# A change to a kernel

A Trainium2 kernel in Tile. Each change is traced through the code before it is run; then its result is given, and at the end why.

## The inputs

From the reference program:

~~~python
D_MODEL = 2048
BATCH = 1
SEQ = 512
DEPTH = 1
GRID_W = 64
CTX_LEN = 256
HEAD_DIM = 128
GDN_HEADS = 8
ATTN_HEADS = 8
KV_HEADS = 2
GQA_GROUP = ATTN_HEADS // KV_HEADS
GDN_WIDTH = GDN_HEADS * HEAD_DIM
ATTN_WIDTH = ATTN_HEADS * HEAD_DIM
KV_WIDTH = KV_HEADS * HEAD_DIM
MIX_WIDTH = GDN_WIDTH + ATTN_WIDTH
IN_COLS = 3 * GDN_WIDTH + GDN_WIDTH + 4 * GDN_HEADS + ATTN_WIDTH + 2 * KV_WIDTH + ATTN_WIDTH
CONV_K = 5
CHUNK = 64
Q_BLOCK = 128
ROPE_THETA = 10000.0
ROPE_HALF = HEAD_DIM // 4
EPS = 1e-6
kernel_name = 'hymba_style_gdn_gqa_diffusion_block'
_drawn_inputs = setup_inputs
def setup_inputs(seed: int = 0) -> dict:
    key = jax.random.key(seed)
    ks = jax.random.split(key, 16)
    nrm = jax.random.normal
    dt = jnp.exp(jax.random.uniform(ks[10], (DEPTH, 2, GDN_HEADS), minval=np.log(1e-3), maxval=np.log(1e-1)))
    return {
        'x': nrm(ks[0], (BATCH, SEQ, D_MODEL), jnp.float32),
        'c': nrm(ks[1], (BATCH, D_MODEL), jnp.float32),
        'ctx': nrm(ks[2], (BATCH, CTX_LEN, D_MODEL), jnp.float32),
        'c_ctx': nrm(ks[3], (D_MODEL,), jnp.float32),
        'w_ada': nrm(ks[4], (DEPTH, D_MODEL, 3 * D_MODEL), jnp.float32) * D_MODEL ** -0.5,
        'b_ada': nrm(ks[5], (DEPTH, 3 * D_MODEL), jnp.float32) * 0.02,
        'norm_w': 1.0 + 0.02 * nrm(ks[6], (DEPTH, D_MODEL), jnp.float32),
        'w_in': nrm(ks[7], (DEPTH, D_MODEL, IN_COLS), jnp.float32) * D_MODEL ** -0.5,
        'conv_w': nrm(ks[8], (DEPTH, CONV_K, 3 * GDN_WIDTH), jnp.float32) * CONV_K ** -0.5,
        'a_log': jnp.log(jax.random.uniform(ks[9], (DEPTH, 2, GDN_HEADS), minval=1.0, maxval=16.0)),
        'dt_bias': dt + jnp.log(-jnp.expm1(-dt)),
        'gdn_norm_w': 1.0 + 0.02 * nrm(ks[11], (DEPTH, HEAD_DIM), jnp.float32),
        'q_norm_w': 1.0 + 0.02 * nrm(ks[12], (DEPTH, HEAD_DIM), jnp.float32),
        'k_norm_w': 1.0 + 0.02 * nrm(ks[13], (DEPTH, HEAD_DIM), jnp.float32),
        'w_out': nrm(ks[14], (DEPTH, MIX_WIDTH, D_MODEL), jnp.float32) * MIX_WIDTH ** -0.5,
        'final_norm_w': 1.0 + 0.02 * nrm(ks[15], (D_MODEL,), jnp.float32),
    }
def setup_inputs(seed=0):
    import zlib
    import numpy as np
    out = dict(_drawn_inputs(seed))
    spreads = {}
    factors = {'b_ada': 3.036,
     'norm_w': 6.168,
     'gdn_norm_w': 8.0,
     'q_norm_w': 8.0,
     'k_norm_w': 8.0,
     'final_norm_w': 2.754}
    for name, (base, spread) in spreads.items():
        noise = np.random.default_rng([zlib.crc32(name.encode()), seed]).standard_normal(out[name].shape)
        drawn = base * np.exp(spread * noise) if base else spread * noise
        out[name] = __import__('jax').numpy.asarray(drawn.astype(out[name].dtype))
    for name, factor in factors.items():
        out[name] = (out[name] * factor).astype(out[name].dtype)
    return out
~~~

## The kernel

This version passes the check below. Parts that the changes do not touch are left out, as marked.

~~~python
from contextlib import ExitStack
import numpy as np
import concourse.bass as bass
import concourse.tile as tile
from concourse import mybir
F32 = mybir.dt.float32
F32R = mybir.dt.float32r
AF = mybir.ActivationFunctionType
ALU = mybir.AluOpType
AX = mybir.AxisListType
PS = bass.MemoryType.PSUM
DR = bass.MemoryType.DRAM
D = 2048
KT = D // 128
CA_BUFS = 1
FS, FV, FQ, FR = 4, 3, 1, 2
GB = 4
NZA = 5
SEQ = 512
CTX = 256
NTOK = SEQ + CTX
NH = 8
EPS = 1e-6
# ... lines 24 to 26 left out
def shape_constants():
# ... lines 28 to 37 left out
    t0, t1 = blocks(le, ge), blocks(ge, le)
    eye = np.eye(128, dtype=np.float32)
    s0, s1 = t1 - eye, t0 - eye
    ones = np.ones((128, 128), np.float32)
    q = np.arange(128)[:, None] % 32
    m16 = ((q < 16) & (np.arange(32)[None, :] >= 16)).astype(np.float32)
    cmain = np.concatenate([eye, ones, m0, m1, m16], 1).astype(np.float32)
# ... lines 45 to 53 left out
    ss = np.stack([-sin, sin], 2).reshape(SEQ, 128)
# ... lines 55 to 57 left out
def build(tc, a):
    nc = tc.nc
    V, S, G, T, SY = nc.vector, nc.scalar, nc.gpsimd, nc.tensor, nc.sync
# ... lines 61 to 63 left out
    def pool(name, bufs=1, **kw):
        return es.enter_context(tc.tile_pool(name=name, bufs=bufs, **kw))
    dram = pool("dram", 1, space=DR)
    cst = pool("cst", 1)
    wp = pool("wp", 1)
    PP = pool("psl", 2, space=PS)
# ... lines 70 to 72 left out
    NG = KT // 2
# ... lines 74 to 76 left out
    hh = (hhL, hhC)
    xts, hls = {}, {}
# ... lines 79 to 82 left out
    def hl(m, k):
        return hls[m, k // 2][:, k % 2]
    def hpass(k, hi, lo):
        return (hi, [t[:, k] for t in hh]), (hi, [hl(m, k) for m in range(2)]), (lo, [t[:, k] for t in hh])
    cmain = cst.tile([128, 416], F32, name="cmain")
    SY.dma_start(cmain, a["cmain"])
    ident, ones = cmain[:, 0:128], cmain[:, 128:256]
# ... lines 90 to 94 left out
    for p_ in (0.5, -0.5):
        expo[p_] = cst.tile([128, 8], F32, name=f"expo{int(p_ * 2) + 1}")
# ... lines 97 to 102 left out
    def split(raw, nm, lo_eng=None):
        hi = wp.tile([128, 512], F32R, tag="whi", bufs=3, name=f"whi_{nm}")
        lo = wp.tile([128, 512], F32R, tag="wlo", bufs=3, name=f"wlo_{nm}")
        S.copy(hi, raw)
        (lo_eng or G).tensor_tensor(out=lo, in0=raw, in1=hi, op=ALU.subtract)
        return hi, lo
    def wpiece(src, nm, shape, lo_eng=None):
        raw = wp.tile([128, 512], F32, tag="wraw", bufs=3, name=f"wraw_{nm}")
# ... lines 111 to 120 left out
        T.matmul(out, lhsT=lh, rhs=rh, start=start, stop=False, skip_group_check=True)
        T.matmul(out, lhsT=lh, rhs=rl, start=False, stop=False, skip_group_check=True)
        T.matmul(out, lhsT=ll, rhs=rh, start=False, stop=stop, skip_group_check=True)
    def proj_tile(col, nm, pl, pc=None):
        for _ in proj_steps(col, nm, pl, pc):
            pass
    def proj_steps(col, nm, pl, pc=None):
        for kq in range(4):
# ... lines 129 to 132 left out
            def one(out, m, k, n, lw, rt):
                T.matmul(out, lhsT=lw, rhs=rt[m], start=k == 0 and n == 0, stop=k == KT - 1 and n == 2,
                         skip_group_check=True)
            if pc is not None and kq == 0:
                for out, m, n_ in ((pl, 0, SEQ), (pc, 1, CTX)):
# ... lines 138 to 141 left out
            for x in passes:
                one(pl, 0, *x)
                if pc is not None:
                    one(pc, 1, *x)
                yield SEQ if pc is None else SEQ + CTX
    es_g = ExitStack()
    PC = es_g.enter_context(tc.tile_pool(name="psc", bufs=1, space=PS))
    PG = es_g.enter_context(tc.tile_pool(name="psg", bufs=1, space=PS))
    PB = es_g.enter_context(tc.tile_pool(name="psb", bufs=1, space=PS))
    PQ = es_g.enter_context(tc.tile_pool(name="psq", bufs=1, space=PS))
    def gtile(shape, nm):
        return PG.tile(shape, F32, tag="g", name=nm)
    def btile(shape, nm):
# ... lines 155 to 165 stand in the diff
        off = n - SEQ
        if not ctx:
            raw = raw[:, CTX + 2:]
        acc = cvp.tile([128, 770], F32, tag="cacc", bufs=CA_BUFS, name=f"cacc_{nm}")
        acc = acc[:, :n]
        def w(j):
            return cvT[:, j * 24 + t:j * 24 + t + 1]
        e = raw[:, 2:]
        S.activation(acc, raw[:, 0:n], AF.Copy, scale=w(0))
        for i0, m in ((off, SEQ), (0, CTX))[:2 if ctx else 1]:
            for j in range(1, 5):
                x = acc[:, i0:i0 + m]
                V.scalar_tensor_tensor(out=x, in0=raw[:, i0 + j:i0 + j + m], scalar=w(j), in1=x,
                                       op0=ALU.mult, op1=ALU.add)
        if ctx:
# ... lines 181 to 186 stand in the diff
    def silu(eng, out, x, t):
        eng.scalar_tensor_tensor(out=out, in0=t, scalar=1.0, in1=x, op0=ALU.add, op1=ALU.mult)
    def mul(eng, out, x, y):
        eng.tensor_tensor(out=out, in0=x, in1=y, op=ALU.mult)
    es_u = ExitStack()
    up = es_u.enter_context(tc.tile_pool(name="up", bufs=1, side="right", reuse_waits="tile"))
    UUs = [up.tile([128, 12, 128], F32, name="UU0")]
    G.memset(UUs[0], 0.0)
# ... lines 195 to 202 left out
    px_ = es_x.enter_context(tc.tile_pool(name="px", bufs=1, side="right", reuse_waits="tile"))
    xraw = [px_.tile([128, 774], F32, name=f"xraw{i}") for i in range(2)]
    es0 = ExitStack()
    p0 = es0.enter_context(tc.tile_pool(name="p0", bufs=1))
    vrow = p0.tile([97, 128], F32, name="vrow")
    crow = p0.tile([120, 128], F32, name="crow")
# ... lines 209 to 211 left out
    def vec_columns():
        pv = gtile([128, 512], "pv")
        T.transpose(out=pv[:, 0:97], in_=vrow, identity=ident[:97, :97])
        T.transpose(out=pv[:, 128:248], in_=crow, identity=ident[:120, :120])
        V.tensor_copy(vT, pv[:, 0:97])
        V.tensor_scalar(out=cvT, in0=pv[:, 128:248], scalar1=0.5, scalar2=None, op0=ALU.mult)
        G.memset(cs, 0.0)
        S.activation(sg, vT[:, 64:96], AF.Tanh, scale=0.5)
        V.tensor_scalar(out=sg, in0=sg, scalar1=0.5, scalar2=0.5, op0=ALU.mult, op1=ALU.add)
        for m in range(2):
            mul(V, cs[:, :, m:m + 1], vT[:, 64 + 16 * m:80 + 16 * m].unsqueeze(2), sg[:, 16 * m:16 * m + 16].unsqueeze(2))
        V.tensor_copy(scol, cs[:, :, 0])
        V.tensor_scalar(out=b1, in0=vT[:, 16:32], scalar1=1.0, scalar2=None, op0=ALU.add)
    es_p0 = ExitStack()
    es_p0.enter_context(tc.manual_schedule(engines={mybir.EngineType.PE}))
    BIG = 6
    def big(shape, nm):
        return p0.tile(shape, F32, tag="big", bufs=BIG, name=nm)
    xss = []
    for t in range(6):
# ... lines 232 to 260 stand in the diff
            for i in range(4):
                c0 = (k + i) * 128
                T.transpose(out=tp[:, i], in_=xt_[:, c0:c0 + 128], identity=ident)
            for i in range(0, 4, 2):
                p_ = (k + i) // 2
# ... lines 266 to 277 stand in the diff
            return v[:, k0:k0 + n].unsqueeze(2).to_broadcast([128, n, 2])
        ada_ps = gtile([128, 512], f"ada{g}")
        for j in range(KT // rows):
            wt = big([128, rows, 2, 256], f"wada{g}_{j}")
            for s in range(2):
                src = w_ada[j * rows * 128:(j + 1) * rows * 128, s * D + k0 * 128:s * D + k0 * 128 + 256]
                SY.dma_start(wt[:, :, s], src.rearrange("(k p) c -> p k c", p=128))
            for r in range(rows):
# ... lines 286 to 292 stand in the diff
        yield
        tp = gtile([128, 4, 128], f"adat{g}")
        for i in range(4):
            T.transpose(out=tp[:, i], in_=part[:, i * 128:(i + 1) * 128], identity=ident)
        V.tensor_reduce(out=md.rearrange("p s i m -> p (s i) m"),
                        in_=tp.rearrange("p a (g m) -> p a m g", g=4)[:, :, 0:2], axis=AX.X, op=ALU.add)
        V.tensor_tensor(out=md[:, 0], in0=md[:, 0], in1=vec(vT), op=ALU.add)
        V.tensor_tensor(out=md[:, 1], in0=md[:, 1], in1=vec(b1), op=ALU.add)
        mul(V, md[:, 1], md[:, 1], vec(vT[:, 48:64]))
    wg = p0.tile([128, KT, 32], F32, name="wg")
    w0 = {}
    def first_weights(k):
        rows = w_in[k * 128:(k + 1) * 128]
        src = rows[:, 0:2048].rearrange("p (s c) -> p s c", s=2)[:, :, 0:256]
        hi, lo = wpiece(src, f"w0_{k}", 256)
        raw, vhi, vlo = [p0.tile([128, 128], t_, tag=i, bufs=3, name=f"{i}{k}")
                         for i, t_ in (("w0r", F32), ("w0h", F32R), ("w0l", F32R))]
        SY.dma_start(raw, rows[:, COL_V:COL_V + 128])
        S.copy(vhi, raw)
        G.tensor_tensor(out=vlo, in0=raw, in1=vhi, op=ALU.subtract)
        w0[k] = (hi[:, 0], vhi, hi[:, 1]), (lo[:, 0], vlo, lo[:, 1])
    hfs = {}
    def make_h(p_):
        md = mds[p_]
# ... lines 317 to 336 stand in the diff
                              (1, 0, vlat, cctx[:, 1]), (0, 1, qlat1, None)):
            for n, (lw, rt) in enumerate(hpass(k, hi[s], lo[s])):
                lw = lw[:, c * 128:(c + 1) * 128]
                fi, la = k == 0 and n == 0, k == KT - 1 and n == 2
                T.matmul(pl, lhsT=lw, rhs=rt[0], start=fi, stop=la, skip_group_check=True)
                if pcx is not None:
# ... lines 343 to 348 stand in the diff
    adv = p0.tile([128, 2, 8, 2, 6], F32, name="adv")
# ... lines 350 to 357 stand in the diff
            V.tensor_copy(gso[:, p_lo:p_lo + n // 2, 0], v[:, 0:n // 2])
            V.tensor_copy(gso[:, p_lo:p_lo + n // 2, 1], v[:, n // 2:n][:, ::-1])
        yield
        gtp = gtile([128, 6, 32], "gtp")
        for p in range(6):
            T.transpose(out=gtp[:, p], in_=gso[:, p].rearrange("g h t -> g (h t)"), identity=ident[:32, :32])
        S.activation(adt[:, 0], adt[:, 0], AF.Exp)
        for hf_ in range(2):
            pr = slice(64 * hf_, 64 * hf_ + 64)
            for v in range(2):
                d = v if hf_ == 0 else 1 - v
                src = gtp[pr].rearrange("t p (k d h) -> t d k h p", k=2, d=2)[:, d]
                V.tensor_copy(gx[pr, :, :, v], src)
                s2 = adt[pr].rearrange("t k (d h) -> t d k h", d=2)[:, d].unsqueeze(3).to_broadcast([64, 2, 8, 6])
                V.tensor_copy(adv[pr, :, :, v], s2)
        S.activation(gsc["beta"], flat(gx[:, 0]), AF.Tanh, scale=0.5)
        V.tensor_scalar(out=gsc["beta"], in0=gsc["beta"], scalar1=0.5, scalar2=0.5, op0=ALU.mult, op1=ALU.add)
        V.tensor_tensor(out=zg, in0=flat(gx[:, 1]), in1=flat(adv[:, 1]), op=ALU.add)
# ... lines 376 to 388 stand in the diff
        first_weights(k)
    SY.dma_start(wg, w_in[:, COL_G:COL_G + 32].rearrange("(k p) c -> p k c", p=128))
    make_h(0)
    klat = PP.tile([128, SEQ], F32, tag="pl", name="klat0")
    vlat = PP.tile([128, SEQ], F32, tag="pl", name="vlat0")
    qlat = stile([128, SEQ], "qlat0", "o")
    klat1 = stile([128, SEQ], "klat1", "k")
    qlat1 = stile([128, SEQ], "qlat1", "s")
    cctx = PC.tile([128, 2, CTX], F32, tag="pc", name="cctx0")
    cctx1 = btile([128, 2, CTX], "cctx1")
# ... lines 399 to 405 stand in the diff
            if k == 8:
                SY.dma_start(ctri, a["ctri"])
# ... lines 408 to 424 stand in the diff
    growd = dram.tile([2, 96, 64], F32, name="growd")
    def gates(h0, h1):
        n = (h1 - h0) * 12
        nm = f"_{h0}"
        cols = slice(h0 * 12, h1 * 12)
        z, u, s_, w_ = [t[:, cols] for t in (zg, ug, s_g, w_g)]
        gg = gg_[:, h0:h1]
        V.tensor_scalar(out=s_, in0=u, scalar1=2.0, scalar2=None, op0=ALU.add)
        V.reciprocal(s_, s_)
        mul(V, s_, s_, u)
        mul(V, w_, s_, s_)
        V.tensor_scalar(out=u, in0=w_, scalar1=1.0 / 17.0, scalar2=None, op0=ALU.mult)
        for d in (15, 13, 11, 9, 7, 5, 3):
            V.scalar_tensor_tensor(out=u, in0=u, scalar=1.0 / d, in1=w_, op0=ALU.add, op1=ALU.mult)
        V.scalar_tensor_tensor(out=u, in0=u, scalar=1.0, in1=s_, op0=ALU.add, op1=ALU.mult)
        V.tensor_scalar(out=u, in0=u, scalar1=2.0, scalar2=None, op0=ALU.mult)
        V.scalar_tensor_tensor(out=z, in0=z, scalar=0.0, in1=u, op0=ALU.max, op1=ALU.add)
        V.scalar_tensor_tensor(out=flat(gg), in0=z, scalar=-1.0, in1=ag[:, cols], op0=ALU.mult, op1=ALU.mult)
# ... lines 443 to 446 left out
        for v in range(2):
            for s in range(2):
                T.matmul(gcv[:, s, :, v], lhsT=tri[2 * s + v], rhs=gg[:, :, v], start=True, stop=True,
                         skip_group_check=True)
        for hf_ in range(2):
            pr = slice(64 * hf_, 64 * hf_ + 64)
# ... lines 453 to 460 left out
        V.tensor_scalar(out=gsc["negeg"][:, cols], in0=gsc["negeg"][:, cols], scalar1=-1.0, scalar2=None, op0=ALU.mult)
        yield
        gtr = gtile([n, 128], "gtr" + nm)
        T.transpose(out=gtr, in_=gsc["gcum"][:, cols], identity=ident)
# ... lines 465 to 509 left out
    def gdn_prep(h):
# ... lines 511 to 519 left out
        ss = gp.tile([128, 10], F32, tag="ss", bufs=2, name=f"ss{nm}")
        NT = gp.tile([128, 6, 64], F32, tag="NT", bufs=1, name=f"NT{nm}")
        jk = NT[:, 0:2].rearrange("p a b -> p (a b)")
        t1 = gtile([128, 4, 128], f"t1{nm}")
# ... lines 524 to 545 left out
        V.tensor_scalar(out=sk[0:64, 2:6], in0=ss[0:64, 0:4], scalar1=EPS, scalar2=None, op0=ALU.add)
        V.tensor_scalar(out=sk[64:128, 2:6], in0=ss[64:128, 4:8], scalar1=EPS, scalar2=None, op0=ALU.add)
        V.tensor_scalar(out=sk[:, 0:2], in0=ss[:, 8:10], scalar1=EPS, scalar2=None, op0=ALU.add)
        V.tensor_scalar(out=sq[64:128], in0=ss[64:128, 0:4], scalar1=EPS, scalar2=EPS * 128.0,
                        op0=ALU.add, op1=ALU.mult)
        V.tensor_scalar(out=sq[0:64], in0=ss[0:64, 4:8], scalar1=EPS, scalar2=EPS * 128.0,
                        op0=ALU.add, op1=ALU.mult)
# ... lines 553 to 555 left out
        G.tensor_tensor(out=vin, in0=sk, in1=expo[0.5][:, :6], op=ALU.pow)
        cc = gp.tile([128, 3, 12], F32, tag="cc", bufs=2, name=f"cc{nm}")
        V.tensor_tensor(out=cc[:, 0].rearrange("p (v q) -> p v q", v=2),
                        in0=gsc["beta"][:, col].rearrange("p (v q) -> p v q", v=2),
                        in1=rk2.unsqueeze(1).to_broadcast([128, 2, 6]), op=ALU.mult)
        V.tensor_scalar(out=cc[:, 1], in0=cc[:, 0], scalar1=-1.0, scalar2=None, op0=ALU.mult)
        mul(V, cc[:, 2], cc[:, 0], gsc["esuf"][:, col])
        G.tensor_tensor(out=gr, in0=gr, in1=gsc["gcum"][:, col].unsqueeze(2).to_broadcast([128, 12, 64]),
                        op=ALU.subtract)
# ... lines 565 to 577 left out
        for s in range(2):
            pr = slice(64 * s, 64 * s + 64)
# ... lines 580 to 582 left out
        V.tensor_tensor(out=gr, in0=gr, in1=cc[:, 1].unsqueeze(2).to_broadcast([128, 12, 64]), op=ALU.mult)
# ... lines 584 to 613 left out
        with tc.high_priority(offset=1500):
# ... lines 615 to 638 left out
        V.transpose(out=flat3(DT), in_=flat3(DD))
# ... lines 640 to 697 left out
    def gdn_scan(h):
# ... lines 699 to 707 left out
        steps = [(0, 0), (0, 1), (1, 1), (1, 0)] + [(0, p) for p in range(2, 6)] + [(1, p) for p in range(5, 1, -1)]
        for si, (v, p) in enumerate(steps):
# ... lines 710 to 714 left out
            halves = ((slice(0, 64), dt_), (slice(64, 128), db))
# ... lines 716 to 719 left out
            else:
                ks = kss[:, si % 2].rearrange("q (d e) -> q d e", d=2)
                r = gp2.tile([128, 128], F32, tag="r", bufs=1, name=f"r{nm}_{si}")
                if lat:
                    T.matmul(ks[:, dt_], lhsT=kq[:, p - 2], rhs=st[:, dt_], start=True, stop=True,
                             skip_group_check=True)
                    T.matmul(ks[:, db], lhsT=kq[:, 9 - p], rhs=st[:, db], start=True, stop=True,
                             skip_group_check=True)
                else:
                    T.matmul(ks, lhsT=kc[:, p].rearrange("c s t -> c (s t)"), rhs=st, start=True, stop=True,
                             skip_group_check=True)
# ... lines 731 to 738 left out
                if lat:
                    with tc.high_priority(offset=1000):
                        for (rows, _), d in zip(halves, (db, dt_)):
                            S.activation(oq[rows, v, p - 2], ks[rows, d], AF.Copy,
                                         scale=gsc["egsw"][rows, gcol:gcol + 1])
# ... lines 744 to 764 left out
            if lat:
                T.matmul(o[:, p - 2], lhsT=IB[:, v * 4 + p - 2], rhs=vn, start=v == 0 and p == 2, stop=v == 1,
                         skip_group_check=True)
# ... lines 768 to 771 left out
        G.tensor_tensor(out=oq[:, 1], in0=osb, in1=oq[:, 1], op=ALU.add)
        V.tensor_tensor(out=osb, in0=oq[:, 1], in1=o, op=ALU.add)
        for p in range(4):
            S.activation(jk, osb[:, p], AF.Square, accum_out=ms[:, p:p + 1])
        V.scalar_tensor_tensor(out=ms, in0=ms, scalar=1.0 / 128.0, in1=sq, op0=ALU.mult, op1=ALU.add)
# ... lines 777 to 786 left out
    A = {}
# ... lines 788 to 800 left out
        V.tensor_scalar(out=ss[:, :n], in0=ss[:, :n], scalar1=1.0 / 128.0, scalar2=EPS, op0=ALU.mult, op1=ALU.add)
        power(ss[:, :n], -0.5)
        V.tensor_tensor(out=out, in0=ps, in1=ss[:, :n].unsqueeze(2).to_broadcast([128, n, 128]), op=ALU.mult)
# ... lines 804 to 807 left out
        V.tensor_tensor(out=y, in0=y, in1=t2, op=ALU.add)
    def split_from(ps_ap, hi, lo):
        S.copy(hi, ps_ap)
        V.tensor_tensor(out=lo, in0=ps_ap, in1=hi, op=ALU.subtract)
# ... lines 812 to 815 left out
    def attn_prep():
# ... lines 817 to 835 left out
        def normed(tp, n, nm, tb, out):
            ss = gp.tile([128, 10], F32, tag="ss", bufs=2, name=f"ss{nm}")
# ... lines 838 to 848 left out
        for kv in range(2):
# ... lines 850 to 857 left out
            for t0, n in parts:
                yield
                tp = transposes(chs, t0, n, bank(f"vtp{kv}{t0}")[:, :n])
                split_from(tp, vah[:, t0:t0 + n, kv * 128:kv * 128 + 128], val[:, t0:t0 + n, kv * 128:kv * 128 + 128])
            chs = load(kvd[1], "kvch10", NTOK) if kv == 0 else load(qad[0], "qc0", SEQ)
            for t0, n in parts:
                yield
                src = kn[:, base + t0:base + t0 + n].rearrange("p t d -> p (t d)")
                tp = transposes(src, 0, n, bank(f"ktp{kv}{t0}")[:, :n])
                sl = slice(t0 * 128, (t0 + n) * 128)
# ... lines 868 to 873 left out
        A["qt"] = [apr.tile([128, SEQ], F32R, tag=i, bufs=2, name=f"{i}0") for i in ("qTh", "qTl")]
        split_from(tp.rearrange("p t c -> p (t c)"), *A["qt"])
    F1, F2, F3 = 3900, 2700, 3200
    PREP_AT = (0, 2, 4, 6, 8, 10, 12, 27, 29, 31, 33)
    def soon():
# ... lines 879 to 899 stand in the diff
    fed = set()
    def feed_k(h):
        pl = PP.tile([128, SEQ], F32, tag="pl", name=f"kl{h}")
        pc = PC.tile([128, CTX], F32, tag="pc", name=f"kx{h}")
        yield from proj_steps(COL_K + h * 128, f"k{h}", pl, pc)
        gdn_post_k(h, take(pl, pc))
    def feed_q(h):
        pl = PP.tile([128, SEQ], F32, tag="pl", name=f"ql{h}")
        yield from proj_steps(COL_Q + h * 128, f"q{h}", pl)
        gdn_post_q(h, take(pl, None))
    def feed_v(h):
        pl = PP.tile([128, SEQ], F32, tag="pl", name=f"vl{h}")
        pc = PC.tile([128, CTX], F32, tag="pc", name=f"vx{h}")
        yield from proj_steps(COL_V + h * 128, f"v{h}", pl, pc)
        gdn_post_v(h, take(pl, pc))
        fed.add(h)
    def feed_kva(i):
        pl = PP.tile([128, SEQ], F32, tag="pl", name=f"kvl{i}")
        pc = PC.tile([128, CTX], F32, tag="pc", name=f"kvx{i}")
# ... lines 919 to 924 left out
    def feed_out(col, nm, dst):
        pl = PP.tile([128, SEQ], F32, tag="pl", name=f"{nm[0]}al{nm[1:]}")
# ... lines 927 to 966 left out
        for _ in gen:
# ... lines 968 to 970 left out
    with first_of_all():
        next(g0, None)
    pull(22000)
    with first_of_all():
        next(g0, None)
    pull(3000)
    with first_of_all():
        next(g0, None)
    prep = gdn_prep(0)
    for i, n in enumerate((3000, 5500, 5500, 4000, 14000, 6000)):
        pull(n)
        next(prep, None)
        if i == 4:
            gdn_post_k(1, raws[3])
    gdn_post_q(1, raws[4])
    es_x.close()
    run(g1, 3000, 9000, 8000)
# ... lines 988 to 994 stand in the diff
        while (h + 1 if h + 1 < NH else "kva") not in fed:
            pull(1)
        scan = gdn_scan(h)
        if h + 1 < NH:
            prep, prep_at = gdn_prep(h + 1), PREP_AT
        else:
# ... lines 1001 to 1003 left out
            apr = es_p.enter_context(tc.tile_pool(name="apr", bufs=1, side="right", reuse_waits="tile"))
            prep, prep_at = attn_prep(), range(1, 36, 2)
        slot = 0
        for n in scan:
            if n is None:
                break
            pull(n)
            if slot in prep_at:
                next(prep, None)
            if slot == 6 and tail is not None:
                next(tail, None)
            slot += 1
        for _ in prep:
# ... lines 1017 to 1019 left out
    next(tail, None)
    for _ in feed:
# ... lines 1022 to 1025 left out
    apm = es_a2.enter_context(tc.tile_pool(name="apm", bufs=1, reuse_waits="tile"))
    mh = [apm.tile([128, SEQ], F32R, name=f"mh{i}") for i in range(1)]
    ml = [apm.tile([128, SEQ], F32R, name=f"ml{i}") for i in range(1)]
    es_M = ExitStack()
    Mp = es_M.enter_context(tc.tile_pool(name="Mp", bufs=1, reuse_waits="tile"))
    M = [Mp.tile([128, SEQ], F32, name=f"M{i}") for i in range(16)]
# ... lines 1032 to 1038 stand in the diff
    def attn_q(h):
# ... lines 1040 to 1062 stand in the diff
    def attn_qt(h, qn):
        tp = transposes(qn.rearrange("p t d -> p (t d)"), 0, 4, ttile([128, 4, 128], f"qtp2{h}"))
# ... lines 1065 to 1095 stand in the diff
        for qi in range(2):
            for jj in range(2):
                j = j2 * 2 + jj
                T.transpose(out=tp3[:, jj, qi * 128:qi * 128 + 128],
                            in_=prs[qi][:, j * 128:j * 128 + 128], identity=ident)
        pth = ap_.tile([128, 2, 256], F32R, tag="pth", bufs=3, name=f"pth{h}_{qp}_{j2}")
        ptl = ap_.tile([128, 2, 256], F32R, tag="ptl", bufs=3, name=f"ptl{h}_{qp}_{j2}")
        split_from(tp3, pth, ptl)
        return pth, ptl
    def attn_spread(h, qp, dg):
        ov = ttile([128, 256], f"ov{h}_{qp}")
        T.matmul(ov, lhsT=ones, rhs=dg.rearrange("p a b -> p (a b)"), start=True, stop=True)
        over = ap_.tile([128, 256], F32, tag="ov", bufs=2, name=f"ov{h}_{qp}")
        S.copy(over, ov)
        return over
    def attn_values(h, qp, pts, over):
        kv = h // 4
        op = PSt.tile([128, 256], F32, tag="o", name=f"o{h}_{qp}")
# ... lines 1114 to 1117 left out
        if (h, qp) in early:
# ... lines 1119 to 1126 left out
        S.activation(e, pl, AF.Tanh, scale=0.5)
# ... lines 1128 to 1131 left out
        for qp in range(2):
# ... lines 1133 to 1138 left out
    zs = list(range(8)) + list(range(8 + NZA, 16))
    def z_piece(n):
# ... lines 1141 to 1143 left out
        return wpiece(src, f"z{i}_{kq}", 128)
    def fillers():
        pieces = [z_piece(0), z_piece(1)]
        over = None
        yield
        for n in range(4 * len(zs)):
            i, kq = zs[n // 4], n % 4
            if n + 2 < 4 * len(zs):
                pieces.append(z_piece(n + 2))
            if kq == 2 and outs:
                gate_out(*outs.pop(0))
            hi, lo = pieces.pop(0)
            if kq == 0:
                pl = PP.tile([128, SEQ], F32, tag="pl", name=f"zl{i}")
            for k4 in range(4):
                k = kq * 4 + k4
# ... lines 1160 to 1170 stand in the diff
            over = i, pl
        z_over(*over)
    def gate_out(c, acc, row):
        pr = PP.tile([128, 512], F32, tag="pl", name=f"gater{c}")
# ... lines 1175 to 1181 stand in the diff
            raw = ap_.tile([128, 512], F32, tag="graw", bufs=GB, name=f"graw{i}")
            SY.dma_start(raw, w_ada[k * 128:(k + 1) * 128, 2 * D + c * 512:2 * D + c * 512 + 512])
            return raw
        def bias(c):
            row = ap_.tile([128, 512], F32, tag="ze", bufs=2, name=f"grow{c}")[0:1]
            SY.dma_start(row, a["b_ada"][:, 2 * D + c * 512:2 * D + c * 512 + 512])
            return row
        raws = [load(i) for i in range(GB - 1)]
        acc = last = None
        yield
        for i in range(4 * KT):
            c, k = divmod(i, KT)
            raw = raws.pop(0)
            if k == 0:
                last, acc = acc, ap_.tile([128, 512], F32, tag="gacc", bufs=2, name=f"gacc{c}")
            if k == 0:
                V.tensor_scalar(out=acc, in0=raw, scalar1=scol[:, k:k + 1], scalar2=None, op0=ALU.mult)
            else:
                V.scalar_tensor_tensor(out=acc, in0=raw, scalar=scol[:, k:k + 1], in1=acc, op0=ALU.mult, op1=ALU.add)
            if i + GB - 1 < 4 * KT:
                raws.append(load(i + GB - 1))
            if k == 3 and c:
                outs.append((c - 1, last, bias(c - 1)))
            yield
        outs.append((3, acc, bias(3)))
# ... lines 1207 to 1209 left out
    for i in range(NZA):
        SY.dma_start(M[8 + i], zad[i])
    rows = gate_rows()
    next(rows)
    gen = fillers()
    es_m4 = ExitStack()
# ... lines 1216 to 1224 stand in the diff
        h, qp = divmod(u, 2)
        more = h + 1 < NH
        prs, pts = None, []
# ... lines 1228 to 1248 stand in the diff
            silu(V, M[8 + u], M[8 + u], e)
            early.update(((u, 0), (u, 1)))
        fill(FQ)
        if more:
            if qp == 0:
                qns = attn_norm(h + 1, qcs.pop(h + 1))
                next(qns)
                if h + 3 < NH:
# ... lines 1257 to 1264 stand in the diff
        pass
    for o_ in outs:
        gate_out(*o_)
    es_m4.close()
    es_p0.close()
    es_p.close()
    es_h.close()
    es_m = ExitStack()
    mp = es_m.enter_context(tc.tile_pool(name="mp", bufs=1, side="right", reuse_waits="tile"))
    for i in range(16):
        if i >= 1:
            mh.append(mp.tile([128, SEQ], F32R, name=f"mh{i}"))
            ml.append(mp.tile([128, SEQ], F32R, name=f"ml{i}"))
        S.copy(mh[i], M[i])
        V.tensor_tensor(out=ml[i], in0=M[i], in1=mh[i], op=ALU.subtract)
    es_M.close()
    es_o = ExitStack()
    op_ = es_o.enter_context(tc.tile_pool(name="op", bufs=1, reuse_waits="tile"))
# ... lines 1283 to 1297 left out
        S.activation(tt, y, AF.Square, accum_out=fss[:, t, c:c + 1])
        mul(V if c == 3 else G, y, y, fwb[:, cs_])
    for c in range(4):
# ... lines 1301 to 1313 left out
        for k in range(KT):
            hi = op_.tile([128, 512], F32R, name=f"wlh{k}")
            lo = op_.tile([128, 512], F32R, name=f"wll{k}")
            raw = op_.tile([128, 512], F32, tag="rawl", bufs=2, name=f"rawl{k}")
# ... lines 1318 to 1321 left out
        for t in range(4):
# ... lines 1323 to 1328 left out
            V.tensor_reduce(out=f, in_=fss[:, t], axis=AX.X, op=ALU.add)
            V.tensor_scalar(out=f, in0=f, scalar1=1.0 / D, scalar2=EPS, op0=ALU.mult, op1=ALU.add)
            power(f, -0.5)
            for q in range(2):
                qs = slice(q * 1024, q * 1024 + 1024)
                if q == 0:
                    S.activation(yx[:, t, qs], yx[:, t, qs], AF.Copy, scale=f)
                else:
                    V.tensor_scalar(out=yx[:, t, qs], in0=yx[:, t, qs], scalar1=f, scalar2=None, op0=ALU.mult)
                SY.dma_start(a["out"][0, t * 128:t * 128 + 128, qs], yx[:, t, qs])
    es_o.close()
    es_m.close()
    es_a2.close()
    es.close()
_INS = ["x", "c", "ctx", "c_ctx", "w_ada", "b_ada", "norm_w", "w_in", "conv_w", "a_log", "dt_bias",
        "gdn_norm_w", "q_norm_w", "k_norm_w", "w_out", "final_norm_w"]
# ... lines 1345 to 1351 stand in the diff
        arr = np.ascontiguousarray(arr)
        arrays[f"in_{name}"] = arr
        aps[name] = nc.dram_tensor(f"in_{name}", arr.shape, mybir.dt.from_np(arr.dtype), kind="ExternalInput").ap()
    aps["out"] = nc.dram_tensor("out_y", (1, SEQ, D), F32, kind="ExternalOutput").ap()
    with tile.TileContext(nc) as tc:
        build(tc, aps)
    r = run_bass_kernel_spmd(nc, [arrays], core_ids=[0])
    return r.results[0]["out_y"]
~~~

## The check

Each version is built for the chip and then run in the instruction-level simulator with its race detector on. The run must end, and the outputs must be finite and agree with the reference within bounds. A version can fail by a data race, a semaphore race, a deadlock, NaN or inf, wrong values, a read of memory that it has not written, or a refusal by the build. The simulator fills memory that was never written with NaN and refuses most reads of bytes that still belong to an earlier tile. Tile gives a tile its slot at its first write; tiles of one tag take their slots in the order in which the code first writes them, while other ready work may be reordered; a deadlock over slots is found when the kernel is built.

## Change 1, to the kernel above

~~~diff
--- before.py
+++ after.py
@@ -155,11 +155,12 @@
         return PB.tile(shape, F32, tag="b", name=nm)
     def stile(shape, nm, tag):
         return PQ.tile(shape, F32, tag=tag, name=nm)
-    def take(pl, pc, raw=None):
+    def take(pl, pc, raw=None, eng=None):
         raw = next_craw() if raw is None else raw
+        copy = S.copy if eng is None else eng.tensor_copy
         if pc is not None:
-            S.copy(raw[:, 2:2 + CTX], pc)
-        S.copy(raw[:, CTX + 4:CTX + 4 + SEQ], pl)
+            copy(raw[:, 2:2 + CTX], pc)
+        copy(raw[:, CTX + 4:CTX + 4 + SEQ], pl)
         return raw
     def conv(t, nm, raw, ctx):
         n = SEQ + (CTX + 2 if ctx else 0)
@@ -181,6 +182,8 @@
             S.activation(e[:, :CTX], acc[:, :CTX], AF.Tanh)
         S.activation(e[:, off:off + SEQ], acc[:, off:], AF.Tanh)
         return acc, e, off
+    def zero(t):
+        S.activation(t, cmain[:, 0:1].to_broadcast([128, t.shape[-1]]), AF.Copy, scale=0.0)
     def power(x, p):
         n = x.shape[-1]
         G.tensor_tensor(out=x, in0=x, in1=expo[p][:, :n], op=ALU.pow)
@@ -232,29 +235,21 @@
         xt_ = big([128, D], f"xs{t}")
         SY.dma_start(xt_, a["ctx"][0, t * 128:(t + 1) * 128] if t < 2 else a["x"][0, (t - 2) * 128:(t - 1) * 128])
         xss.append(xt_)
-        if t == 1:
-            SY.dma_start(vrow[64:80], a["c"].rearrange("b (k p) -> (b k) p", p=128))
-            SY.dma_start(vrow[80:96], a["c_ctx"].rearrange("(k p) -> k p", p=128))
-            SY.dma_start(vrow[0:48], a["b_ada"].rearrange("b (k p) -> (b k) p", p=128))
-            SY.dma_start(vrow[48:64], a["norm_w"].rearrange("b (k p) -> (b k) p", p=128))
-            SY.dma_start(vrow[96:97], a["gdn_norm_w"])
-            SY.dma_start(crow, a["conv_w"][0].rearrange("j (t p) -> (j t) p", p=128))
+    SY.dma_start(vrow[64:80], a["c"].rearrange("b (k p) -> (b k) p", p=128))
+    SY.dma_start(vrow[80:96], a["c_ctx"].rearrange("(k p) -> k p", p=128))
+    SY.dma_start(vrow[0:48], a["b_ada"].rearrange("b (k p) -> (b k) p", p=128))
+    SY.dma_start(vrow[48:64], a["norm_w"].rearrange("b (k p) -> (b k) p", p=128))
+    SY.dma_start(vrow[96:97], a["gdn_norm_w"])
+    SY.dma_start(crow, a["conv_w"][0].rearrange("j (t p) -> (j t) p", p=128))
     banks = [lambda nm: stile([128, 4, 128], nm, "k"), lambda nm: stile([128, 4, 128], nm, "s"),
              lambda nm: stile([128, 4, 128], nm, "o"), lambda nm: btile([128, 4, 128], nm)]
     ssx = p0.tile([128, 6], F32, name="ssx")
-    ssh = p0.tile([128, 6, 2], F32, name="ssh")
+    rb = p0.tile([128, NTOK], F32, name="rb")
     def turn(t):
         xt_ = xss[t]
-        for q in range(2):
-            junk = p0.tile([128, D // 2], mybir.dt.bfloat16, tag="junk", bufs=1, name=f"junk{t}{q}")
-            S.activation(junk, xt_[:, q * 1024:q * 1024 + 1024], AF.Square, accum_out=ssh[:, t, q:q + 1])
-        V.tensor_tensor(out=ssx[:, t:t + 1], in0=ssh[:, t, 0:1], in1=ssh[:, t, 1:2], op=ALU.add)
-        V.tensor_scalar(out=ssx[:, t:t + 1], in0=ssx[:, t:t + 1], scalar1=1.0 / D, scalar2=EPS,
-                        op0=ALU.mult, op1=ALU.add)
-        power(ssx[:, t:t + 1], -0.5)
-        for eng, c0, c1 in ((V, 0, 1536), (G, 1536, 2048)):
-            eng.tensor_scalar(out=xt_[:, c0:c1], in0=xt_[:, c0:c1], scalar1=ssx[:, t:t + 1], scalar2=None,
-                              op0=ALU.mult)
+        junk = p0.tile([128, D], mybir.dt.bfloat16, tag="junk", bufs=1, name=f"junk{t}")
+        r = ssx[:, t:t + 1]
+        S.activation(junk, xt_, AF.Square, accum_out=r)
         m, tok = (1, t * 128) if t < 2 else (0, t * 128 - CTX)
         for k in range(0, KT, 4):
             tp = banks[k // 4](f"xt{t}_{k}")
@@ -266,12 +261,22 @@
                 if (m, p_) not in xts:
                     xts[m, p_] = low_tile(m, p_, F32, "x")
                 dst = xts[m, p_][:, :, tok:tok + 128]
-                if p_ in (2, 5, 7):
+                if p_ == 5:
                     S.copy(dst, tp[:, i:i + 2])
                 else:
                     V.tensor_copy(dst, tp[:, i:i + 2])
+        V.tensor_scalar(out=r, in0=r, scalar1=1.0 / D, scalar2=EPS, op0=ALU.mult, op1=ALU.add)
+        power(r, -0.5)
+        rd = p0.tile([128, 128], F32, tag="rd", bufs=2, name=f"rd{t}")
+        V.tensor_scalar(out=rd, in0=ident, scalar1=r, scalar2=None, op0=ALU.mult)
+        return rd
+    def spread(t, rd):
+        rp = PC.tile([128, 128], F32, tag="pc", name=f"rp{t}")
+        T.matmul(rp, lhsT=ones, rhs=rd, start=True, stop=True)
+        t0 = (t + 4) % 6 * 128
+        S.copy(rb[:, t0:t0 + 128], rp)
     mds = {}
-    def ada(g):
+    def ada(g, halves=False):
         n, k0, rows = 2, 2 * g, 4
         md = mds[g] = p0.tile([128, 2, 2, 2], F32, tag="md", bufs=4, name=f"md{g}")
         def vec(v):
@@ -286,7 +291,7 @@
                 kk = j * rows + r
                 T.matmul(ada_ps[32 * r:32 * r + 32], lhsT=cs[:, kk], rhs=wt[:, r].rearrange("p s c -> p (s c)"),
                          start=kk < 4, stop=kk >= KT - 4, skip_group_check=True)
-            if j == 1:
+            if j == 1 and halves:
                 yield
         part = p0.tile([128, 512], F32, tag="part", bufs=2, name=f"part{g}")
         V.tensor_copy(part, ada_ps)
@@ -317,20 +322,25 @@
         for i in range(2):
             k = 2 * p_ + i
             hf = hfs[k] = p0.tile([128, NTOK], F32, tag="hf", bufs=3, name=f"hf{k}")
-            for m_, t0, t1 in ((0, CTX, NTOK), (1, 0, CTX)):
-                V.tensor_scalar(out=hf[:, t0:t1], in0=xts[m_, p_][:, i], scalar1=md[:, 1, i, m_:m_ + 1],
-                                scalar2=md[:, 0, i, m_:m_ + 1], op0=ALU.mult, op1=ALU.add)
-                S.copy(hh[m_][:, k], hf[:, t0:t1])
+            for m_, t0, t1 in ((0, 0, SEQ), (1, SEQ, NTOK)):
+                V.scalar_tensor_tensor(out=hf[:, t0:t1], in0=xts[m_, p_][:, i], scalar=md[:, 1, i, m_:m_ + 1],
+                                       in1=rb[:, t0:t1], op0=ALU.mult, op1=ALU.mult)
+                S.activation(hh[m_][:, k], hf[:, t0:t1], AF.Identity, bias=md[:, 0, i, m_:m_ + 1])
         for m_ in range(2):
             hls[m_, p_] = low_tile(m_, p_, F32R, "h")
-        for k in (2 * p_, 2 * p_ + 1):
-            for m_, t0, t1 in ((0, CTX, NTOK), (1, 0, CTX)):
-                V.tensor_tensor(out=hl(m_, k), in0=hfs[k][:, t0:t1], in1=hh[m_][:, k], op=ALU.subtract)
+        for i in range(2):
+            k = 2 * p_ + i
+            for m_, t0, t1 in ((0, 0, SEQ), (1, SEQ, NTOK)):
+                V.scalar_tensor_tensor(out=hl(m_, k), in0=hfs[k][:, t0:t1], scalar=md[:, 0, i, m_:m_ + 1],
+                                       in1=hh[m_][:, k], op0=ALU.add, op1=ALU.subtract)
     def gate_sums(p_):
-        for k in (2 * p_, 2 * p_ + 1):
+        for i in range(2):
+            k = 2 * p_ + i
             for j in range(3):
                 T.matmul(gps[32 * j:32 * j + 32], lhsT=wg[:, k], rhs=hfs[k][:, 256 * j:256 * j + 256],
                          start=False, stop=k == KT - 1, skip_group_check=True)
+            T.matmul(gps[96:128, 0:2], lhsT=wg[:, k], rhs=mds[p_][:, 0, i], start=False, stop=k == KT - 1,
+                     skip_group_check=True)
     def project(k):
         hi, lo = w0[k]
         for s, c, pl, pcx in ((2, 0, klat, cctx[:, 0]), (2, 1, klat1, cctx1[:, 0]), (0, 0, qlat, None),
@@ -343,6 +353,7 @@
                     T.matmul(pcx, lhsT=lw, rhs=rt[1], start=fi and s != 1, stop=la, skip_group_check=True)
             yield
     gsb = p0.tile([32, NTOK], F32, name="gsb")
+    gsh = p0.tile([32, 2], F32, name="gsh")
     gso = p0.tile([32, 6, 2, 64], F32, name="gso")
     gx = p0.tile([128, 2, 8, 2, 6], F32, name="gx")
     adt = p0.tile([128, 2, 16], F32, name="adt")
@@ -350,8 +361,11 @@
     def flat(t):
         return t.rearrange("p h v q -> p (h v q)")
     def gates_in():
+        V.tensor_copy(gsh, gps[96:128, 0:2])
         for j in range(3):
-            V.tensor_copy(gsb[:, 256 * j:256 * j + 256], gps[32 * j:32 * j + 32])
+            c0 = (j + 1) % 3 * 256
+            V.tensor_scalar(out=gsb[:, c0:c0 + 256], in0=gps[32 * j:32 * j + 32], scalar1=gsh[:, j // 2:j // 2 + 1],
+                            scalar2=None, op0=ALU.add)
         for lo_c, n in ((0, 4), (4, 8)):
             v = gsb[:, lo_c * 64:(lo_c + n) * 64].rearrange("p (c t) -> p c t", t=64)
             p_lo = 0 if n == 4 else 2
@@ -376,13 +390,17 @@
         V.tensor_copy(ag, flat(adv[:, 0]))
         V.scalar_tensor_tensor(out=ug, in0=zg, scalar=-1.0, in1=zg, op0=ALU.mult, op1=ALU.min)
         S.activation(ug, ug, AF.Exp)
+    rds = []
     for t in range(6):
-        turn(t)
+        rds.append(turn(t))
         if t == 1:
             vec_columns()
+        if t:
+            spread(t - 1, rds[t - 1])
         if t == 4:
-            first = ada(0)
+            first = ada(0, True)
             next(first)
+    spread(5, rds[5])
     next(first)
     next(first, None)
     for k in range(2):
@@ -399,7 +417,8 @@
     gps = cctx1[:, 1]
     for g in range(NG):
         slot = 0
-        ahead = ada(g + 1) if g + 1 < NG else gates_in()
+        ahead = ada(g + 1, g < 2) if g + 1 < NG else gates_in()
+        steps = (5, 9, 10) if g < 2 else (6, 8) if g == 2 else (3, 5)
         for k in (2 * g, 2 * g + 1):
             if k + 2 < KT:
                 first_weights(k + 2)
@@ -408,17 +427,20 @@
                 SY.dma_start(adt[:, 0], a["a_log"].rearrange("b d h -> b (d h)").to_broadcast([128, 16]))
                 SY.dma_start(adt[:, 1], a["dt_bias"].rearrange("b d h -> b (d h)").to_broadcast([128, 16]))
             for _ in project(k):
-                if slot == (3 if g == 0 else 0):
+                if slot == (0 if g + 1 == NG else steps[0]):
                     gate_sums(g)
                 if g + 1 < NG:
-                    if slot in (2, 4, 6):
+                    if slot in steps:
                         next(ahead, None)
-                    if slot == 6:
-                        make_h(g + 1)
+                        if slot == steps[-1]:
+                            make_h(g + 1)
                 elif slot == 1:
                     with tc.high_priority(offset=2500):
                         next(ahead)
                 slot += 1
+        if g < 2:
+            next(ahead, None)
+            make_h(g + 1)
     with tc.high_priority(offset=2500):
         next(ahead, None)
     es0.close()
@@ -879,21 +901,22 @@
         return tc.high_priority(offset=1500)
     def first_of_all():
         return tc.high_priority(offset=2500)
-    raws = [take(klat, cctx[:, 0]), take(qlat, None), take(vlat, cctx[:, 1]),
-            take(klat1, cctx1[:, 0], xraw[0]), take(qlat1, None, xraw[1])]
+    with tc.high_priority(offset=4000):
+        raws = [take(klat, cctx[:, 0]), take(qlat, None), take(vlat, cctx[:, 1], None, V),
+                take(klat1, cctx1[:, 0], xraw[0]), take(qlat1, None, xraw[1])]
     gdn_post_k(0, raws[0])
     gdn_post_q(0, raws[1])
     gdn_post_v(0, raws[2])
     gp = es_g.enter_context(tc.tile_pool(name="gp", bufs=1, reuse_waits="tile"))
     ktoks = [gp.tile([128, 6, 2, 128], F32, name=f"ktok{i}") for i in range(2)]
     for i in range(2):
-        G.memset(ktoks[i], 0.0)
+        zero(ktoks[i].rearrange("p a s d -> p (a s d)"))
     nd2s = [dram.tile([48, 32, 32], F32, name=f"nd2{i}") for i in range(2)]
     for t in nd2s:
         SY.dma_start(t, UUs[0][0:48, 0:8].rearrange("p a b -> p (a b)").rearrange("p (j i) -> p j i", i=32))
     IBs = [gp.tile([128, 8, 128], F32, name=f"IB{i}") for i in range(2)]
     for i in range(2):
-        G.memset(IBs[i], 0.0)
+        zero(IBs[i].rearrange("p a d -> p (a d)"))
     kvd = dram.tile([4, 128, NTOK], F32, name="kvd")
     qad = dram.tile([NH, 128, SEQ], F32, name="qad")
     zad = dram.tile([NZA, 128, SEQ], F32, name="zad")
@@ -988,7 +1011,7 @@
     es1.close()
     gp2 = es_g.enter_context(tc.tile_pool(name="gp2", bufs=1, reuse_waits="tile"))
     UUs.append(gp2.tile([128, 12, 128], F32, name="UU1"))
-    G.memset(UUs[1], 0.0)
+    zero(UUs[1].rearrange("p a d -> p (a d)"))
     run(prep, 5000, 30000, 5000, 7000, 6000)
     tail = None
     for h in range(NH):
@@ -1032,7 +1055,6 @@
     ap_ = es_p.enter_context(tc.tile_pool(name="ap", bufs=1, reuse_waits="tile"))
     PSs = es_p.enter_context(tc.tile_pool(name="pss", bufs=1, space=PS, reuse_waits="tile"))
     PSt = es_p.enter_context(tc.tile_pool(name="pst", bufs=1, space=PS, reuse_waits="tile"))
-    SC = 128.0 ** -0.5
     def ttile(shape, nm):
         return PSt.tile(shape, F32, tag="t", bufs=2, name=nm)
     kTh, kTl, vah, val = [A[i] for i in ("kTh", "kTl", "vah", "val")]
@@ -1040,23 +1062,23 @@
         qc = ap_.tile([128, SEQ], F32, tag="qc", bufs=2, name=f"qc{h}")
         SY.dma_start(qc, qad[h])
         return qc
+    scs = {0: ap_.tile([128, 4], F32, name="sc0")}
+    G.memset(scs[0], 128.0 ** -0.5)
     def attn_norm(h, qc):
         tp = transposes(qc, 0, 4, ttile([128, 4, 128], f"qtp{h}"))
         qn = ap_.tile([128, 4, 128], F32, tag="qn", bufs=1, name=f"qn{h}")
-        ss = ap_.tile([128, 4], F32, tag="hss", bufs=2, name=f"hss{h}")
+        ss = scs[h] = ap_.tile([128, 4], F32, tag="hss", bufs=2, name=f"hss{h}")
         jk = ap_.tile([128, 128], mybir.dt.bfloat16, tag="hjk", bufs=1, name=f"hjk{h}")
         S.copy(qn, tp)
         for t in range(4):
             S.activation(jk, qn[:, t], AF.Square, accum_out=ss[:, t:t + 1])
-        V.tensor_scalar(out=ss, in0=ss, scalar1=1.0 / 128.0, scalar2=EPS, op0=ALU.mult, op1=ALU.add)
+        V.tensor_scalar(out=ss, in0=ss, scalar1=128.0 * EPS, scalar2=None, op0=ALU.add)
         power(ss, -0.5)
-        yield qn
-        mul(V, qn, qn, ss.unsqueeze(2).to_broadcast([128, 4, 128]))
+        yield
         t2 = ap_.tile([128, 4, 128], F32, tag="rt2", bufs=1, name=f"rt2{h}")
         tb = A["tab"]
         mul(V, t2.rearrange("p t (a s r) -> p (t a) s r", a=2, s=2), swapped(qn),
             tb[:, 1].rearrange("p t (a s r) -> p (t a) s r", a=2, s=2))
-        yield qn
         mul(V, qn, qn, tb[:, 0])
         V.tensor_tensor(out=qn, in0=qn, in1=t2, op=ALU.add)
         yield qn
@@ -1065,31 +1087,32 @@
         qt = [apr.tile([128, SEQ], F32R, tag=i, bufs=2, name=f"{i}{h}") for i in ("qTh", "qTl")]
         split_from(tp.rearrange("p t c -> p (t c)"), *qt)
         return qt
-    def attn_scores(h, qp, qTh, qTl):
+    def attn_scores(h, qp, qTh, qTl, sc):
         kv = h // 4
         sp = PSs.tile([128, 2 * NTOK], F32, tag="s", name=f"s{h}_{qp}")
         sos = [sp[:, qi * NTOK:(qi + 1) * NTOK] for qi in range(2)]
-        mxs = [ap_.tile([128, 2], F32, tag="mx", bufs=4, name=f"mx{h}_{qp}_{qi}") for qi in range(2)]
         for qi in range(2):
             qsl = slice((qp * 2 + qi) * 128, (qp * 2 + qi + 1) * 128)
             for c0, c1 in (((0, 512), (512, 768)) if qi == 0 else ((0, 256), (256, 768))):
                 mm3(sos[qi][:, c0:c1], qTh[:, qsl], qTl[:, qsl], kTh[:, kv, c0:c1], kTl[:, kv, c0:c1], True, True)
-        for qi in range(2):
-            V.tensor_reduce(out=mxs[qi][:, 0:1], in_=sos[qi], axis=AX.X, op=ALU.max)
-            V.tensor_scalar(out=mxs[qi][:, 0:1], in0=mxs[qi][:, 0:1], scalar1=-SC, scalar2=None, op0=ALU.mult)
-        return sos, mxs
-    def attn_exp(h, qp, sos, mxs):
+        mx = ap_.tile([128, 2, 2], F32, tag="mx", bufs=3, name=f"mx{h}_{qp}")
+        V.tensor_reduce(out=mx[:, 0], in_=sp.rearrange("p (a c) -> p a c", a=2), axis=AX.X, op=ALU.max)
+        V.scalar_tensor_tensor(out=mx[:, 0], in0=mx[:, 0], scalar=-1.0, in1=sc[:, 2 * qp:2 * qp + 2],
+                               op0=ALU.mult, op1=ALU.mult)
+        return sos, mx
+    def attn_exp(h, qp, sos, mx, sc):
         prs = []
         for qi in range(2):
             pr = ap_.tile([128, NTOK], F32, tag="pr", bufs=4, name=f"pr{h}_{qp}_{qi}")
-            S.activation(pr, sos[qi], AF.Exp, bias=mxs[qi][:, 0:1], scale=SC, accum_out=mxs[qi][:, 1:2])
+            S.activation(pr, sos[qi], AF.Exp, bias=mx[:, 0, qi:qi + 1], scale=sc[:, 2 * qp + qi:2 * qp + qi + 1],
+                         accum_out=mx[:, 1, qi:qi + 1])
             prs.append(pr)
-        return prs, mxs
-    def attn_over(h, qp, mxs):
+        return prs
+    def attn_over(h, qp, mx):
         dg = ap_.tile([128, 2, 128], F32, tag="dg", bufs=2, name=f"dg{h}_{qp}")
-        for qi in range(2):
-            V.reciprocal(mxs[qi][:, 1:2], mxs[qi][:, 1:2])
-            V.tensor_scalar(out=dg[:, qi], in0=ident, scalar1=mxs[qi][:, 1:2], scalar2=None, op0=ALU.mult)
+        V.reciprocal(mx[:, 1], mx[:, 1])
+        V.tensor_tensor(out=dg, in0=ident.unsqueeze(1).to_broadcast([128, 2, 128]),
+                        in1=mx[:, 1].unsqueeze(2).to_broadcast([128, 2, 128]), op=ALU.mult)
         return dg
     def attn_pt(h, qp, prs, j2):
         tp3 = ttile([128, 2, 256], f"pt{h}_{qp}_{j2}")
@@ -1160,11 +1183,6 @@
                 for m, (lw, rt) in enumerate(((hi[:, k4], hhL[:, k]), (hi[:, k4], hl(0, k)), (lo[:, k4], hhL[:, k]))):
                     T.matmul(pl, lhsT=lw, rhs=rt, start=k == 0 and m == 0, stop=k == KT - 1 and m == 2,
                              skip_group_check=True)
-                if n >= 2 and k4 % 2 == 0:
-                    pace[0] += 66
-                    while pace[0] >= 8 * len(zs) - 12:
-                        pace[0] -= 8 * len(zs) - 12
-                        next(rows, None)
                 if over is not None and k == 1:
                     z_over(*over)
                 yield
@@ -1175,7 +1193,7 @@
         T.matmul(pr[0:32], lhsT=ones[:, 0:32], rhs=acc, start=True, stop=True)
         V.tensor_tensor(out=row, in0=row, in1=pr[0:1], op=ALU.add)
         SY.dma_start(grd[:, c * 512:c * 512 + 512], row)
-    outs, pace = [], [0]
+    outs = []
     def gate_rows():
         def load(i):
             c, k = divmod(i, KT)
@@ -1216,9 +1234,12 @@
     es_m4.enter_context(tc.manual_schedule(engines={mybir.EngineType.Activation, mybir.EngineType.DVE,
                                                     mybir.EngineType.Pool}))
     next(gen)
-    def fill(n):
-        for _ in range(n):
-            next(gen, None)
+    def fill(n, gates=0):
+        for i in range(max(n, gates)):
+            if i < n:
+                next(gen, None)
+            if i < gates:
+                next(rows, None)
     qt = A["qt"]
     before = None
     for u in range(2 * NH + 1):
@@ -1228,21 +1249,18 @@
         if before is not None:
             pts = [attn_pt(before[0], before[1], before[2], j2) for j2 in range(2)]
         if h < NH:
-            sos, mxs = attn_scores(h, qp, *qt)
+            sos, mx = attn_scores(h, qp, *qt, scs[h])
         if before is not None:
             pts.append(attn_pt(before[0], before[1], before[2], 2))
-            over = attn_spread(before[0], before[1], before[3])
+            over = attn_spread(before[0], before[1], dg)
         if h < NH:
-            prs, mxs = attn_exp(h, qp, sos, mxs)
-            if qp == 1 and more:
-                next(qns)
-            fill(FS + 5 * (before is None))
+            prs = attn_exp(h, qp, sos, mx, scs[h])
             if qp == 1 and more:
                 qn = next(qns)
+            fill(FS + 5 * (before is None), 2)
         if before is not None:
-            fill(FV)
+            fill(FV, 2)
             attn_values(before[0], before[1], pts, over)
-        dg = attn_over(h, qp, mxs) if h < NH else None
         if u < NZA:
             e = ap_.tile([128, SEQ], F32, tag="ze", bufs=2, name=f"zae{u}")
             S.activation(e, M[8 + u], AF.Tanh, scale=0.5)
@@ -1257,8 +1275,10 @@
                     qcs[h + 3] = attn_q(h + 3)
             else:
                 qt = attn_qt(h + 1, qn)
+        if h < NH:
+            dg = attn_over(h, qp, mx)
         fill(FR)
-        before = h, qp, prs, dg
+        before = h, qp, prs
     for _ in gen:
         pass
     for _ in rows:
@@ -1345,7 +1365,7 @@
 def kernel(**inputs):
     import concourse.bacc as bacc
     from concourse.bass_utils import run_bass_kernel_spmd
-    nc = bacc.Bacc("TRN2", target_bir_lowering=False, num_devices=1, dynamic_dma_scratch_size=2048)
+    nc = bacc.Bacc("TRN2", target_bir_lowering=False, num_devices=1, dynamic_dma_scratch_size=1024)
     arrays, aps = {}, {}
     cmain, ctri, rope = shape_constants()
     for name, arr in [(n, inputs[n]) for n in _INS] + [("cmain", cmain), ("ctri", ctri), ("rope", rope)]:
~~~

### Trace

1. Inventory, in diff order.
- `take` gains `eng`; `zero(t)` is an ACT Copy of a broadcast `cmain` column with scale 0.
- The `vrow`/`crow` loads follow all six x loads. `turn` transposes raw x and returns `rd`; `spread` puts `rp` in PSUM tag "pc" and copies it to `rb`. `junk` doubles in size.
- `ada` gets `halves`; `make_h` uses `rb` and a late bias; `gate_sums` writes `gps[96:128, 0:2]`; `gates_in` adds `gsh`.
- New `steps` schedule; `take` under priority 4000; three memset groups become `zero`.
- Attention: `SC` removed, `scs` added, `mx` is [128,2,2], `attn_norm` has two yields, `attn_over` moves, `fill` drives `rows`. DMA scratch goes from 2048 to 1024.

2. `turn`/`spread` values. `r` is the sum of squares, then r/D+EPS, then pow -0.5. `rd = ident * r`, and `ones.T @ rd` puts r_j in column j of every row. `t0 = (t + 4) % 6 * 128`: t=0 gives 512, t=1 gives 640, t=2 gives 0, t=5 gives 384. So `rb` holds the latent at 0..511 and ctx at 512..767, as `((0, 0, SEQ), (1, SEQ, NTOK))` reads it. All six spreads are written before `make_h(0)`, so no column is unwritten.

3. Can `rd` (bufs=2) or `rp` (bufs=1) lock, with PE in program order? Trip t=2 writes rd2 in rd0's slot. rd0's reader `spread(0)` was issued in trip 1, before `turn(2)`. `rp{t}` waits only for the ACT copy of rp{t-1}, whose matmul precedes it on PE. `cctx0` takes "pc" after rp5's copy. No cycle.

4. Six x tiles fill "big" (6 × 8 KiB). `ada(0, True)` at t=4 needs two weight tiles before its yield; xs0 and xs1 have had their transposes and squares issued. `vec_columns` at t=1 waits for the vrow loads, which wait for nothing later. This order holds.

5. `ada` progress. `project` yields once per tuple, five per k, so slots are 0..9 for each g. `steps = (5, 9, 10)` holds a 10 that is never reached: is a call missing? For g<2 there are three segments: next at 5, next at 9, then `next(ahead, None)` and `make_h(g + 1)` after the loop. The third is served there. g=2 runs `ada(3, False)`, two segments, at 6 and 8, with `make_h(3)` at 8. g=3..6 use 3 and 5. `ada(0, True)` gets its three calls. Every `md` is complete before its `make_h`.

6. `hf` has three slots. For g=0, hf3 needs hf0's, last read by `gate_sums(0)` at slot 5 and by the earlier subtraction; `make_h(1)` comes after slot 9. In g=3, `gate_sums(3)` at slot 3 precedes `make_h(4)` at 5. In g=7 the sums run at slot 0 and `gates_in` at slot 1. `md` has 4 slots and no more than two or three are live.

7. Algebra of h: `hf = x * md1 * rb`, `hh = round(hf + md0)`, `lo = (hf + md0) - hh`. The gates lose wg·md0, which the new matmul restores with `rhs=mds[p_][:, 0, i]`, two columns m=0 latent, m=1 ctx. `gates_in`: j=0,1 use `gsh` column 0 and go to 256 and 512; j=2 uses column 1 and goes to 0. That is the ctx-first order the following `v` slices expect.

8. Does `gps[96:128]` accumulate on stale data? It sits in the cctx1 bank, quadrant 3, and the first write has `start=False`. The tuple (2,1,klat1,cctx1[:,0]) at k=0, n=0 has start true with 128 output partitions. The Trainium skill's PSUM page says such a matmul clears bits over the whole 2 KiB bank and all written quadrants. It is issued in slot 1, the gate matmul first at slot 5, and no later start hits this bank, since fi holds only at k=0. So the first write overwrites and the next fifteen add. Start partition 96 with M=32 is a legal column tile.

9. The `gates_in` operands: `tensor_scalar` with in0 in PSUM at partition 32j and a scalar in SBUF at 0. The skill's VectorE page describes hangs only behind two SBUF tensor inputs in different quadrants; here there is one tensor, in PSUM. `gsh` is written by the copy just above.

10. `zero`: sizes 1536, 1024 and 1536, contiguous views; the source is finite `cmain`, times 0.0 gives 0. `cmain` lives in `cst` and is loaded at the start. `take` on V is a plain PSUM-to-SBUF copy. Priority 4000 does not remove dependencies; the `next_craw` slot count is in lines left out.

11. Attention scale. For h≥1, pow(sum + 128·EPS, -0.5) equals 128^-0.5 / sqrt(mean + EPS), so the old normalisation times SC. RoPE is linear per row, so scaling can move past it. Query rows are the partitions of `sos`, and block 2qp+qi matches `sc[:, 2 * qp + qi...]`. sc is positive, so max then negate holds. Head 0 stays normalised in `attn_prep` and uses memset 128^-0.5. Whether `SC` occurs in omitted lines is unseen.

12. `hss` has two slots. hss(h+1) is written in u=2h after its exp; hss(h-1) was last read by exp in u=2h-1. `mx` with three slots is last read in its own u. The single `next(qns)` at qp=0 reaches the bare yield, and `qn = next(qns)` at qp=1 reaches `yield qn`. No call receives None as qn, and `attn_qt` comes later in that trip.

13. `dg` is assigned at the end of u and read by `attn_spread` in u+1 before reassignment; at u=16 it is the one from u=15. Its two broadcast inputs are SBUF, partition 0. In manual order DVE does `attn_over` after exp, and nothing that exp awaits lies behind it.

14. `rows` pace. exp-side fills give 2 × 16 and value-side 2 × 16, 64 in all; `for _ in rows` runs the final append. Could `gacc` (bufs=2) lock DVE? The entry for c-1 is appended at i=16c+3, and acc(c+1) is first written 13 row steps later, over three trips of u. Ten filler steps per u make about 32, while `gate_out` comes up at kq==2 every 16. It is therefore issued first. `grow` in tag "ze" first appears at i=19, in u=5, after the last `zae4`; at most one `z_over` falls before its `gate_out`.

15. Space: p0 grows by `rb` 3072, `junk` 2048, `rd` 1024 and a small `gsh`, less `ssh`; scratch gives back 1024. The total cannot be formed. The printed DMAs are issued from SY, which has no SBUF descriptor ring, so the smaller scratch is not drawn upon by them.

16. Weighing: no printed line leads to a fault. The riskiest new access is the `start=False` write to `gps[96:128, 0:2]`, closed by the k=0 klat1 context matmul's start over all four quadrants. The remaining doubt is SBUF space in p0 and omitted lines. The forecast is a pass.

Verdict before the run: it passes the check (chance of passing: 84 in 100).

### Result

The version passed the check. It also gave the right result on a Trainium2 chip.

## Why change 1 passed

A near version deadlocked:

~~~text
DeadlockException: Deadlock detected!
Tile rp4_420 (needed by I-421, InstMatmult from kernel.py::275) is waiting for a slot of tag 'g' of pool 'psg' (bufs=1); all of that tag's slots are held by ada0_371.
Tile whi_w0_3_537 (needed by I-539, InstTensorCopy from kernel.py::106) is waiting for a slot of tag 'whi' of pool 'wp' (bufs=3); all of that tag's slots are held by whi_w0_0_453, whi_w0_1_465, whi_w0_2_501.
Tile w0h3_542 (needed by I-545, InstTensorCopy from kernel.py::316) is waiting for a slot of tag 'w0h' of pool 'p0' (bufs=3); all of that tag's slots are held by w0h0_458, w0h1_470, w0h2_506.
[cut]
~~~

From that version to this one:

~~~diff
--- before.py
+++ after.py
@@ -272,5 +272,5 @@
         return rd
     def spread(t, rd):
-        rp = gtile([128, 128], f"rp{t}")
+        rp = PC.tile([128, 128], F32, tag="pc", name=f"rp{t}")
         T.matmul(rp, lhsT=ones, rhs=rd, start=True, stop=True)
         t0 = (t + 4) % 6 * 128
~~~

The easiest break is the slot that `rp` takes. At t=4, `first = ada(0, True)` and `next(first)` write `ada_ps`, a `gtile` (pool `psg`, tag "g", one slot), and stop at `if j == 1 and halves`. Its reader `V.tensor_copy(part, ada_ps)` follows the matmuls of j=2 and j=3, which are traced only at the later `next(first)`, after both `spread(4, ...)` and `spread(5, rds[5])`.

PE is under `manual_schedule`, so it keeps that order. `rp = PC.tile([128, 128], F32, tag="pc", ...)` keeps the case right: no other tile of tag "pc" is open then, and each `rp` is freed by `S.copy(rb[:, t0:t0 + 128], rp)`.

With `gtile` in that line, rp4 needs the slot of ada0, ada0 is freed only after matmuls that stand behind rp4's matmul on PE, and the ring closes. The message names exactly this: rp4 waits on tag 'g' of 'psg', held by ada0. Its `whi` and `w0h` entries are likely work stalled behind the same ring. The rule comes from the code and the message: one slot per tag, PE in written order.

The trace in hindsight. The forecast was right. Step 3 decided it: "rp{t} waits only for the ACT copy of rp{t-1}", with `cctx0` taking "pc" afterwards. It rules out a cycle without mentioning the open `ada_ps` of t=4, the tile that made the near version lock. Recounts agree: six `rb` blocks, three segments for g<2, sixteen k for the `gps[96:128, 0:2]` sum, 64 row steps, 13 steps from 16c+3 to 16(c+1). Steps 10, 11 and 15 rested partly on left-out lines (`next_craw`, other uses of `SC`, the space total), as did step 14 for the tag that `z_over` uses. The build and simulator pass settles names, space and slots. The correct output on the chip, reported separately, supports the bank clearing in step 8.

To carry over. When a tile is written between two halves of a generator that leaves a single-slot PSUM tile open, and PE runs in written order, check that the new tile's tag differs from the open one and that its own slot is freed without PE work traced behind a PE instruction that needs that slot.
